# A change to a kernel

A Trainium2 kernel in Tile for eight cores. Each change is traced through the code before it is run; then its result is given, and at the end why.

## The inputs

From the reference program:

~~~python
D_MODEL = 1024
BATCH = 1
SEQ = 512
DEPTH = 1
DEC_BATCH = 1
DEC_SEQ = 1024
PAST_LEN = 128
D_RNN = D_MODEL
N_LRU_HEADS = 8
LRU_BLOCK = D_RNN // N_LRU_HEADS
LRU_C = 8.0
CONV_A_WIDTH = 4
CONV_A_LEFT = 2
D_FNET = D_MODEL // 2
N_FNET_GROUPS = 4
FNET_GROUP = D_FNET // N_FNET_GROUPS
D_FF = 2816
CONV_F_WIDTH = 3
CONV_F_LEFT = 1
N_MOD = 6
RMS_EPS = 1e-6
D_IN = 2 * D_RNN + D_FNET + 2 * D_MODEL
kernel_name = "hybrid_rglru_fnet_convffn_encoder"
_drawn_inputs = setup_float32
def setup_float32(seed: int = 0) -> dict:
    key = jax.random.key(0)
    ks = jax.random.split(key, 32)
    f32 = jnp.float32
    nrm = lambda k, shape, scale: jax.random.normal(k, shape, f32) * scale
    p = jax.random.uniform(ks[13], (DEPTH, 2, D_RNN), f32, 0.9, 0.999)
    return {
        'x_prompt': nrm(ks[0], (BATCH, SEQ, D_MODEL), 1.0),
        'x_sample': nrm(ks[1], (DEC_BATCH, DEC_SEQ, D_MODEL), 1.0),
        'c_prompt': nrm(ks[2], (BATCH, D_MODEL), 1.0),
        'c_sample': nrm(ks[3], (DEC_BATCH, D_MODEL), 1.0),
        'w_ada': nrm(ks[4], (DEPTH, D_MODEL, N_MOD * D_MODEL), D_MODEL ** -0.5),
        'b_ada': nrm(ks[5], (DEPTH, N_MOD * D_MODEL), 0.02),
        'g_pre_mix': 1.0 + nrm(ks[6], (DEPTH, D_MODEL), 0.02),
        'w_in': nrm(ks[7], (DEPTH, D_MODEL, D_IN), D_MODEL ** -0.5),
        'conv_w': nrm(ks[8], (DEPTH, CONV_A_WIDTH, D_RNN), CONV_A_WIDTH ** -0.5),
        'conv_b': nrm(ks[9], (DEPTH, D_RNN), 0.02),
        'w_lru_a': nrm(ks[10], (DEPTH, 2, N_LRU_HEADS, LRU_BLOCK, LRU_BLOCK), LRU_BLOCK ** -0.5),
        'b_lru_a': nrm(ks[11], (DEPTH, 2, D_RNN), 0.02),
        'w_lru_x': nrm(ks[12], (DEPTH, 2, N_LRU_HEADS, LRU_BLOCK, LRU_BLOCK), LRU_BLOCK ** -0.5),
        'b_lru_x': nrm(ks[14], (DEPTH, 2, D_RNN), 0.02),
        'lru_lambda': jnp.log(p) - jnp.log1p(-p),
        'w_a_out': nrm(ks[15], (DEPTH, D_RNN, D_MODEL), D_RNN ** -0.5),
        'w_b_out': nrm(ks[16], (DEPTH, D_FNET, D_MODEL), D_FNET ** -0.5),
        'w_o': nrm(ks[17], (DEPTH, D_MODEL, D_MODEL), D_MODEL ** -0.5),
        'g_post_mix': 1.0 + nrm(ks[18], (DEPTH, D_MODEL), 0.02),
        'g_pre_ffn': 1.0 + nrm(ks[19], (DEPTH, D_MODEL), 0.02),
        'w_up': nrm(ks[20], (DEPTH, D_MODEL, 2 * D_FF), D_MODEL ** -0.5),
        'ffn_conv_w': nrm(ks[21], (DEPTH, CONV_F_WIDTH, 2 * D_FF), CONV_F_WIDTH ** -0.5),
        'ffn_conv_b': nrm(ks[22], (DEPTH, 2 * D_FF), 0.02),
        'w_down': nrm(ks[23], (DEPTH, D_FF, D_MODEL), D_FF ** -0.5),
        'g_post_ffn': 1.0 + nrm(ks[24], (DEPTH, D_MODEL), 0.02),
    }
def setup_float32(seed=0):
    import zlib
    import numpy as np
    out = dict(_drawn_inputs(seed))
    spreads = {}
    factors = {'g_pre_mix': 4.285,
     'conv_b': 2.863,
     'b_lru_a': 8.0,
     'b_lru_x': 8.0,
     'g_post_mix': 5.209,
     'g_pre_ffn': 13.772,
     'ffn_conv_b': 16.051,
     'g_post_ffn': 20.907}
    for name, (base, spread) in spreads.items():
        noise = np.random.default_rng([zlib.crc32(name.encode()), seed]).standard_normal(out[name].shape)
        drawn = base * np.exp(spread * noise) if base else spread * noise
        out[name] = __import__('jax').numpy.asarray(drawn.astype(out[name].dtype))
    for name, factor in factors.items():
        out[name] = (out[name] * factor).astype(out[name].dtype)
    return out
def setup_inputs():
    return {k: jnp.asarray(v).astype(jnp.bfloat16) for k, v in setup_float32(0).items()}
~~~

## The kernel

This version passes the check below. Parts that the changes do not touch are left out, as marked.

~~~python
from contextlib import ExitStack
import ml_dtypes
import numpy as np
# ... lines 4 to 9 stand in the diff
OP = mybir.AluOpType
GROUPS = [list(range(8))]
CORES = ("core_a", "core_b", "hbm")
D = 1024
NS, NP = 1024, 512
WS, WP = NS // 8 + 2, NP // 8 + 2
W = WS + WP
DFF = 2816
NFT = DFF // 128
EPS = 1e-6
# ... lines 20 to 29 left out
def _dft_tables():
    bf = ml_dtypes.bfloat16
    def seq(n, per):
# ... lines 33 to 44 left out
    both = np.concatenate([seq(NS, NS // 8), seq(NP, NP // 8)], 1)
    return both.astype(bf), ch.astype(bf)
# ... lines 47 to 52 left out
    return m.reshape(8 * 128, 4).astype(ml_dtypes.bfloat16)
class InOrder:
    def __init__(self, tc, eng):
        self.tc, self.eng = tc, eng
    def __getattr__(self, name):
        fn = getattr(self.eng, name)
        def call(*args, **kwargs):
            return self.tc.keep_in_program_order(fn(*args, **kwargs))
# ... lines 61 to 68 stand in the diff
    mask_d = nc.inline_tensor(_halo_mask(), name="halo_mask_tbl")
# ... lines 70 to 75 stand in the diff
    with ExitStack() as es:
        const = es.enter_context(tc.sbuf_pool(name="const", bufs=1))
        wts = es.enter_context(tc.sbuf_pool(name="wts", bufs=1))
        mid = es.enter_context(tc.sbuf_pool(name="mid", bufs=1))
        s1es = ExitStack()
        s1 = s1es.enter_context(tc.sbuf_pool(name="s1", bufs=1))
        mm = s1.tile([128, 2, 1536], BF, name="mm")
        gya = s1.tile([128, 1536], BF, name="gya")
        xas = s1.tile([128, NS + 3], BF, name="xas")
        xap = s1.tile([128, NP + 3], BF, name="xap")
# ... lines 86 to 93 stand in the diff
        s0es = ExitStack()
        s0 = s0es.enter_context(tc.sbuf_pool(name="s0", bufs=1))
        crow = const.tile([16, 128], BF, name="crow")
        ACT.dma_start(out=crow[0:8, :], in_=ins["c_sample"][0, :].rearrange("(k p) -> k p", p=128))
        ACT.dma_start(out=crow[8:16, :], in_=ins["c_prompt"][0, :].rearrange("(k p) -> k p", p=128))
        idb = const.tile([128, 128], BF, name="idb")
        ACT.dma_start(out=idb[:], in_=idb_d[:, :])
        lamb = const.tile([128, 2], BF, name="lamb")
        with nc.allow_non_contiguous_dma("two columns"):
            ACT.dma_start(out=lamb[:], in_=ins["lru_lambda"][0, :, :].rearrange("d p -> p d"))
# ... lines 104 to 109 stand in the diff
            in_=wada[0, :, bass.ds(pid * 256, 256)].rearrange("(k p) n -> p k n", p=128),
        )
        xin = []
        for c in range(3):
            t = s0.tile([128, 4, D], BF, name=f"xin{c}")
            xin.append(t)
        def load_x(c, h):
            hs = slice(2 * h, 2 * h + 2)
            SP.dma_start(out=xin[c][:, hs, :],
# ... lines 119 to 121 left out
        v1row = const.tile([56, 128], BF, name="v1row")
        v2row = const.tile([9, 128], BF, name="v2row")
        v3row = const.tile([24, 128], BF, name="v3row")
        POOL.dma_start(out=v1row[0:48, :], in_=ins["b_ada"][0, :].rearrange("(k p) -> k p", p=128))
        POOL.dma_start(out=v1row[48:56, :], in_=ins["g_pre_mix"][0, :].rearrange("(k p) -> k p", p=128))
        idf = const.tile([16, 16], F32, name="idf")
        POOL.dma_start(out=idf[:], in_=idf_d[:, :])
        def win_cols(base, n, at):
            SP.dma_start(
                out=wall[:, :, at : at + n],
                in_=win[0, :, bass.ds(pid * n + base, n)].rearrange("(k p) n -> p k n", p=128),
            )
        load_x(1, 0)
        for t, n in ((xas, NS), (xap, NP)):
            POOL.memset(t[:, 0:2], 0.0)
            POOL.memset(t[:, n + 2 : n + 3], 0.0)
        for gi in range(3):
            for lo, n in ((0, 128), (WS, 64)):
                POOL.memset(send[:, 0:1, gi, lo : lo + 1], 0.0)
# ... lines 141 to 148 stand in the diff
        pt = ps1.enter_context(tc.psum_pool(name="pt", bufs=3))
        pm = ps1.enter_context(tc.psum_pool(name="pm", bufs=4))
        px = ps1.enter_context(tc.psum_pool(name="px", bufs=1))
        POOL.dma_start(out=v2row[0:4, :], in_=ins["conv_w"][0, :, :])
        POOL.dma_start(out=v2row[4:5, :], in_=ins["conv_b"][:, :])
        POOL.dma_start(out=v2row[5:7, :], in_=ins["b_lru_a"][0, :, :])
        POOL.dma_start(out=v2row[7:9, :], in_=ins["b_lru_x"][0, :, :])
        sel = const.tile([2, 2, 128], BF, name="sel")
# ... lines 157 to 162 stand in the diff
        DVE.tensor_scalar(csb[:], csl[:], 0.5, None, OP.mult)
        cps = px.tile([128, 16], BF, name="px")
        PE.transpose(cps[:], csb[:], idb[0:16, 0:16])
# ... lines 166 to 183 stand in the diff
                PE.matmul(mps[:], cTv[:, k, :], wt[:, k, :], start=(k == 0), stop=(k == 7))
            mrow = const.tile([2, n], F32, name=f"mrow{n}")
            DVE.tensor_copy(mrow[:], mps[:])
            for g in gated:
                DVE.tensor_copy(g, mrow[0:1, 0:1])
            with tc.collective(replica_groups=GROUPS, shared_outs=[gathered[:]], sems=1) as cc:
                (recv,) = cc.sems
                inc = cc.remote_dma_broadcast_einops(
                    gathered[:], mrow[:], remote_sem=recv, repeat="R p f -> S (R p) f"
# ... lines 193 to 199 stand in the diff
        DVE.tensor_copy(vT[:], vps[:])
# ... lines 201 to 214 stand in the diff
            in_=wada[0, :, bass.ds(pid * 512 + 2048, 512)].rearrange("(k p) n -> p k n", p=128),
        )
        dft = s1.tile([128, 8 * 2 * WS + 4 * 2 * WP], BF, name="dft")
        SP.dma_start(out=dft[:], in_=dft_d[bass.ds(pid * 128, 128), :])
        dft_s = dft[:, 0 : 8 * 2 * WS].rearrange("p (t n) -> p t n", t=8)
        dft_p = dft[:, 8 * 2 * WS :].rearrange("p (t n) -> p t n", t=4)
        chan = s1.tile([128, 256], BF, name="chan")
        SP.dma_start(out=chan[:], in_=chan_d[:, :])
        xos = s0.tile([128, D], BF, name="xos")
        xop = s0.tile([64, D], BF, name="xop")
        xoh = s0.tile([4, D], BF, name="xoh")
        SP.dma_start(out=xos[:], in_=xs[0, bass.ds(pid * 128, 128), :])
        SP.dma_start(out=xop[:], in_=xp[0, bass.ds(pid * 64, 64), :])
        wA = wts.tile([128, 8, D], BF, name="wA", tag="ta")
        wB = wts.tile([128, 4, D], BF, name="wB", tag="tb")
        wO = wts.tile([128, 8, D], BF, name="wO", tag="to")
        SP.dma_start(out=wA[:], in_=ins["w_a_out"][0].rearrange("(k p) n -> p k n", p=128))
        SP.dma_start(out=wB[:], in_=ins["w_b_out"][0].rearrange("(k p) n -> p k n", p=128))
        SP.dma_start(out=wO[:], in_=ins["w_o"][0].rearrange("(k p) n -> p k n", p=128))
        wup_blocks = [(0, 4), (4, 4), (8, 4), (12, 4), (16, 4), (20, 2)]
        wupv = ins["w_up"][0].rearrange("(k p) n -> p k n", p=128)
        def load_up(pool, b, n):
            t = pool.tile([128, 2, 8, n * 128], BF, name=f"wup{b}", tag=f"up{b}")
            for g in range(2):
                c0 = g * DFF + b * 128
                SP.dma_start(out=t[:, g], in_=wupv[:, :, c0 : c0 + n * 128])
            return t
        ssq = s1.tile([128, 12], F32, name="ssq")
        rln = s1.tile([128, 12], F32, name="rln")
        rstd = s1.tile([128, 12], F32, name="rstd")
        dgp = s0es.enter_context(tc.sbuf_pool(name="dgp", bufs=4))
# ... lines 246 to 252 stand in the diff
                    DVE.scalar_tensor_tensor(mm[:, 1, 0:D], xin[c][:, t, :], 1.0, xin[c][:, t, :],
                                             OP.mult, OP.mult, accum_out=ssq[:, i : i + 1])
            sl = slice(c * 4 + 2 * h, c * 4 + 2 * h + 2)
            ACT.activation(rln[:, sl], ssq[:, sl], AF.Sqrt, scale=1.0 / D, bias=eps_t[:])
            DVE.reciprocal(rstd[:, sl], rln[:, sl])
            for t in range(2 * h, 2 * h + 2):
                i = c * 4 + t
                dg = dgp.tile([128, 128], BF, name="dg")
                DVE.tensor_scalar(dg[:], idb[:], rstd[:, i : i + 1], None, OP.mult)
                for kh in range(2):
                    tp = pt.tile([128, 4, 128], F32, name="tp")
                    for k in range(4):
                        kk = kh * 4 + k
                        PE.matmul(tp[:, k, :], xin[c][:, t, kk * 128 : (kk + 1) * 128], dg[:],
                                  start=True, stop=True)
                    dst = hT[:, kh * 4 : kh * 4 + 4, i * 128 : (i + 1) * 128]
                    if kh == 0:
                        ACT.copy(dst, tp[:])
                    else:
                        DVE.tensor_copy(dst, tp[:])
        norm_half(0, 0)
        norm_half(0, 1)
        mp = px.tile([128, 2, 16], F32, name="px")
        for j in range(2):
            PE.transpose(mp[:, j, :], g1[:, j * 128 : (j + 1) * 128], idf[:])
        mv = mp[:].rearrange("p j (m r s) -> p m s r j", m=2, r=4, s=2)
        shb = const.tile([128, 2, 8], BF, name="shb")
        a1 = const.tile([128, 2, 8], F32, name="a1")
        bview = lambda o: (bada[:, o : o + 8].rearrange("p (r j) -> p r j", j=2)
                           .unsqueeze(1).broadcast_to([128, 2, 4, 2]))
        DVE.tensor_tensor(a1[:].rearrange("p s (r j) -> p s r j", j=2), mv[:, 1], bview(8), OP.add)
        DVE.scalar_tensor_tensor(a1[:], a1[:], 1.0, gpre.unsqueeze(1).broadcast_to([128, 2, 8]),
                                 OP.add, OP.mult)
# ... lines 286 to 295 stand in the diff
                for k in range(8):
                    PE.matmul(ups[:, g, :], wall[:, k, cols[g] : cols[g] + 128], shv[:, k, :],
# ... lines 298 to 310 stand in the diff
                in_=ins[n][0, :].rearrange("(k p) -> k p", p=128),
            )
        POOL.dma_start(out=xoh[0:1, :], in_=xs[0, bass.ds((pid * 128 + 1023) % 1024, 1), :])
        POOL.dma_start(out=xoh[1:2, :], in_=xs[0, bass.ds((pid * 128 + 128) % 1024, 1), :])
        POOL.dma_start(out=xoh[2:3, :], in_=xp[0, bass.ds((pid * 64 + 511) % 512, 1), :])
        POOL.dma_start(out=xoh[3:4, :], in_=xp[0, bass.ds((pid * 64 + 64) % 512, 1), :])
        mask = const.tile([128, 4], BF, name="mask")
        POOL.dma_start(out=mask[:], in_=mask_d[bass.ds(pid * 128, 128), :])
        frow = s1.tile([88, 2, 128], BF, name="frow")
        fcw = ins["ffn_conv_w"]
        POOL.dma_start(out=frow[:, 0, :], in_=fcw[0, 0:2, :].rearrange("t (c p) -> (t c) p", p=128))
        POOL.dma_start(out=frow[0:44, 1, :], in_=fcw[0, 2, :].rearrange("(c p) -> c p", p=128))
        POOL.dma_start(
            out=frow[44:88, 1, :], in_=ins["ffn_conv_b"][0, :].rearrange("(c p) -> c p", p=128)
        )
# ... lines 326 to 332 stand in the diff
            for k in range(8):
                PE.matmul(pa[:], wsel(c)[:, k, 0:128], hT[:, k, c * 512 : (c + 1) * 512],
                          start=(k == 0), stop=(k == 7))
            dstx = xap[:, 2 : 2 + NP] if c == 2 else xas[:, 2 + c * 512 : 2 + (c + 1) * 512]
# ... lines 337 to 349 stand in the diff
        DVE.tensor_copy(vT2[:], vps2[:])
        convw, convb = vT2[:, 0:4], vT2[:, 4:5]
        half_b = const.tile([128, 4], F32, name="half_b")
        DVE.tensor_scalar(half_b[:], vT2[:, 5:9], 0.5, None, OP.mult)
        cdiag = const.tile([128, 4, 128], BF, name="cdiag")
        for t in range(4):
            DVE.tensor_scalar(cdiag[:, t, :], idb[:], convw[:, t : t + 1], None, OP.mult)
        ix = mid.tile([128, 2, 1536], BF, name="ix", tag="yb")
        def lru_conv(c):
            buf, o = (xap, 0) if c == 2 else (xas, c * 512)
            pc = pm.tile([128, 512], F32, name="pm")
            for t in range(4):
                PE.matmul(pc[:], cdiag[:, t, :], buf[:, o + t : o + t + 512],
                          start=(t == 0), stop=(t == 3))
            DVE.tensor_scalar(xc[:, c * 512 : (c + 1) * 512], pc[:], convb, None, OP.add)
        def lru_gates(c):
            cs = slice(c * 512, (c + 1) * 512)
            for g in range(2):
                for d in range(2):
                    pg = pm.tile([128, 512], F32, name="pm")
                    PE.matmul(pg[:], wlru[:, g, d, :], xc[:, cs], start=True, stop=True)
                    dst = thr if g == 0 else thi
                    ACT.activation(dst[:, d, cs], pg[:], AF.Tanh, scale=0.5,
                                   bias=half_b[:, 2 * g + d : 2 * g + d + 1])
            DVE.scalar_tensor_tensor(ix[:, :, cs], thi[:, :, cs], 1.0,
                                     xc[:, cs].unsqueeze(1).broadcast_to([128, 2, 512]),
                                     OP.add, OP.mult)
        aa = thr
        hh = mm
        def lru_decay(cs, n):
            for d in range(2):
                a2 = s1.tile([128, n], F32, name=f"a2{n}")
                ACT.activation(a2[:], thr[:, d, cs], AF.Exp, scale=sp8[:, d : d + 1],
                               bias=sp8[:, d : d + 1])
                DVE.tensor_scalar(mm[:, d, cs], a2[:], 1.0, 1.0, OP.min, OP.subtract)
# ... lines 385 to 391 stand in the diff
                    DVE.tensor_tensor_scan(hh[:, 0, lo:hi], aa[:, 0, lo:hi], ix[:, 0, lo:hi], 0.0,
                                           OP.mult, OP.add)
                else:
                    rev = lambda t: t[:, 1, lo:hi][:, ::-1]
                    DVE.tensor_tensor_scan(rev(hh), rev(aa), rev(ix), 0.0, OP.mult, OP.add)
            DVE.tensor_add(hh[:, 0, lo:hi], hh[:, 0, lo:hi], hh[:, 1, lo:hi])
        norm_half(2, 0)
        proj_xa(0)
        norm_half(2, 1)
# ... lines 401 to 406 stand in the diff
        bias_cols(1, 4)
        DVE.tensor_scalar(hub[:], ub[:, 2:4, :], 0.5, None, OP.mult)
# ... lines 409 to 418 stand in the diff
        lru_conv(2)
        lru_decay(slice(0, NS), NS)
        g2 = const.tile([16, 512], F32, name="g2")
        mod_part(wa2, 512, g2)
        lru_gates(2)
        proj_xb(2)
        lru_decay(slice(NS, NS + NP), NP)
        xT = mid.tile([128, 8, W], BF, name="xT")
        p1 = pt.tile([128, 8, 128], BF, name="tp")
        for k in range(8):
            PE.transpose(p1[:, k, :], xos[:, k * 128 : (k + 1) * 128], idb[:])
        DVE.tensor_copy(xT[:, :, 1:129], p1[:])
        p2 = pt.tile([128, 8, 64], BF, name="tp")
        for k in range(8):
            PE.transpose(p2[:, k, :], xop[:, k * 128 : (k + 1) * 128], idb[0:64, 0:64])
        DVE.tensor_copy(xT[:, :, WS + 1 : WS + 65], p2[:])
        p3 = pt.tile([128, 8, 4], BF, name="tp")
        for k in range(8):
            PE.transpose(p3[:, k, :], xoh[:, k * 128 : (k + 1) * 128], idb[0:4, 0:4])
        DVE.tensor_copy(xT[:, :, 0:1], p3[:, :, 0:1])
        DVE.tensor_copy(xT[:, :, 129:131], p3[:, :, 1:3])
        DVE.tensor_copy(xT[:, :, W - 1 : W], p3[:, :, 3:4])
        s0es.close()
        s1b = s1es.enter_context(tc.sbuf_pool(name="s1b", bufs=1, reuse_waits="tile"))
        xbg = s1b.tile([128, 8, 768], BF, name="xbg")
        with tc.collective(replica_groups=GROUPS, shared_outs=[xbg[:]], sems=1) as cc:
            (recv,) = cc.sems
            inc = cc.remote_dma_broadcast_einops(
# ... lines 447 to 457 stand in the diff
        def win_halo(gi):
            v = send[:, :, gi, :]
            for lo, n in ((0, 128), (WS, 64)):
                POOL.tensor_copy(v[:, 1:8, lo : lo + 1], v[:, 0:7, lo + n : lo + n + 1])
# ... lines 462 to 491 stand in the diff
        DVE.tensor_mul(mp, hh[:, 0, NS:].rearrange("p (b n) -> p b n", n=64),
                       gya[:, NS:].rearrange("p (b n) -> p b n", n=64))
        win_halo(0)
        own = mid.tile([128, 8, 3 * W], BF, name="own", tag="own")
        with tc.collective(replica_groups=GROUPS, shared_outs=[own[:]], sems=1) as cc:
            (recv,) = cc.sems
            inc = cc.remote_dma_broadcast_einops(
                own[:], send[:].rearrange("p b g w -> p b (g w)"), remote_sem=recv,
                rearrange="R p S f -> S p R f")
            POOL.memset(mm[0:1, 0, 0:1], 0.0)
# ... lines 502 to 514 stand in the diff
            pf2 = pm.tile([128, W], F32, name="pm")
            for lo, src, n in ((0, 0, WS), (WS, 2 * WS, WP)):
                for q in range(2):
                    PE.matmul(pf2[:, lo : lo + n], chan[:, q * 128 : (q + 1) * 128],
                              pq[:, m, src + q * n : src + (q + 1) * n],
                              start=(q == 0), stop=(q == 1))
            ACT.copy(FT[:, m, :], pf2[:])
        for m in range(4):
# ... lines 523 to 552 stand in the diff
            pb = pm.tile([128, W], F32, name="pm")
            for k in range(4):
                PE.matmul(pb[:], wB[:, k, j * 128 : (j + 1) * 128], FT[:, k, :],
                          start=(k == 0), stop=(k == 3))
            ACT.copy(yb[:, j, :], pb[:])
        ps1.close()
        s1es.close()
        s2 = es.enter_context(tc.sbuf_pool(name="s2", bufs=1, reuse_waits="tile"))
        wup = {}
        for b, n in wup_blocks:
            wup[b] = load_up(s2, b, n)
        wd = []
        wdv = ins["w_down"][0].rearrange("(k p) n -> p k n", p=128)
        for b, n, pool, tag in ((0, 8, wts, "ta"), (8, 8, wts, "to"), (16, 4, wts, "tb"), (20, 2, s2, "td")):
            t = pool.tile([128, n, D], BF, name=f"wd{b}", tag=tag)
            for i in range(0, n, 4):
                e = min(i + 4, n)
                SP.dma_start(out=t[:, i:e, :], in_=wdv[:, b + i : b + e, :])
            wd += [t[:, i, :] for i in range(n)]
        ps2 = ExitStack()
        pm = ps2.enter_context(tc.psum_pool(name="pm2", bufs=5))
# ... lines 574 to 576 left out
        mg = s2.tile([128, 8, W], BF, name="mg")
        x1 = s2.tile([128, 8, W], BF, name="x1")
        h2 = s2.tile([128, 8, W], BF, name="h2")
        wins = ((0, WS), (WS, WP))
        og = [s2.tile([128, 8, n], BF, name=f"og{gi}", tag=f"og{gi}") for gi, (lo, n) in enumerate(wins)]
        sq = [s2.tile([128, 8, n], BF, name=f"sq{gi}", tag=f"sq{gi}") for gi, (lo, n) in enumerate(wins)]
        def mix_merge(gi):
            lo, n = wins[gi]
            sl = slice(lo, lo + n)
            for j in range(8):
                pa = pm.tile([128, n], F32, name="pm")
                for k in range(8):
                    PE.matmul(pa[:], wA[:, k, j * 128 : (j + 1) * 128], own[:, k, sl],
# ... lines 590 to 592 left out
                DVE.tensor_mul(t2[:], yb[:, j, sl], own[:, j, 2 * W + lo : 2 * W + lo + n])
                DVE.tensor_mul(t1[:], pa[:], own[:, j, W + lo : W + lo + n])
                DVE.tensor_add(mg[:, j, sl], t1[:], t2[:])
        def mix_out(gi):
            lo, n = wins[gi]
            for j in range(8):
                po = pm.tile([128, n], F32, name="pm")
                for k in range(8):
                    PE.matmul(po[:], wO[:, k, j * 128 : (j + 1) * 128], mg[:, k, lo : lo + n],
                              start=(k == 0), stop=(k == 7))
                ACT.activation(sq[gi][:, j, :], po[:], AF.Square)
                if gi:
                    ACT.mul(og[gi][:, j, :], po[:], mo2[:, 0, gi, j : j + 1])
                else:
                    DVE.tensor_scalar(og[gi][:, j, :], po[:], mo2[:, 0, gi, j : j + 1], None, OP.mult)
        def inv_rms(gi, nm):
            lo, n = wins[gi]
# ... lines 610 to 618 left out
        def norm_mix(gi):
            lo, n = wins[gi]
# ... lines 621 to 631 left out
        def norm_ffn(gi):
            lo, n = wins[gi]
            r2 = inv_rms(gi, "rb")
            for h in range(2):
# ... lines 636 to 638 left out
                for j in range(4 * h, 4 * h + 4):
                    sc, sh = mo2[:, 2, gi, j : j + 1], mo2[:, 1, gi, j : j + 1]
                    if j in (2, 3, 5):
                        ACT.activation(h2[:, j, lo : lo + n], og[gi][:, j, :], AF.Identity,
                                       scale=sc, bias=sh)
# ... lines 644 to 650 left out
        def up_tile(b, i, lo, n):
            ct = b + i
            res = []
            for g in range(2):
                pu = pm.tile([128, n], F32, name="pm")
# ... lines 656 to 660 left out
                ACT.activation(t0[:], pu[:, 1 : n - 1], AF.Identity,
                               scale=fv[:, 0, 44 + ci : 45 + ci], bias=fv[:, 1, 44 + ci : 45 + ci])
                DVE.scalar_tensor_tensor(t0[:], pu[:, 0 : n - 2], fv[:, 0, ci : ci + 1], t0[:],
                                         OP.mult, OP.add)
                DVE.scalar_tensor_tensor(t0[:], pu[:, 2:n], fv[:, 1, ci : ci + 1], t0[:],
                                         OP.mult, OP.add)
                res.append(t0)
            gl = wk.tile([128, n - 2], BF, name="gl")
            ACT.activation(gl[:], res[1][:], AF.Gelu_apprx_tanh)
            DVE.tensor_mul(f[:, ct, lo : lo + n - 2], res[0][:], gl[:])
# ... lines 671 to 690 left out
        for gi, (lo, n) in enumerate(((0, 128), (WS, 64))):
            xr = s2.tile([n, D], BF, name=f"x1t{gi}")
            q1 = pr.tile([n, D], BF, name="pr")
            for k in range(8):
                PE.transpose(q1[:, k * 128 : (k + 1) * 128], x1[:, k, lo + 1 : lo + 1 + n], idb[:])
            ACT.copy(xr[:], q1[:])
            x1t.append(xr)
        toks = ((0, 128), (WS, 64))
        fg = [s2.tile([128, 8, n], BF, name=f"fg{gi}", tag=f"og{gi}") for gi, (lo, n) in enumerate(toks)]
        fq = [s2.tile([128, 8, n], BF, name=f"fq{gi}", tag=f"sq{gi}") for gi, (lo, n) in enumerate(toks)]
        qt = [None, None]
        ss = [None, None]
        def down_cols(gi, j):
            lo, n = toks[gi]
            pd = pm.tile([128, n], F32, name="pm")
            for k in range(NFT):
                PE.matmul(pd[:], wd[k][:, j * 128 : (j + 1) * 128], f[:, k, lo : lo + n],
                          start=(k == 0), stop=(k == NFT - 1))
            DVE.tensor_scalar(fg[gi][:, j, :], pd[:], mo2[:, 3, gi, j : j + 1], None, OP.mult)
            ACT.activation(fq[gi][:, j, :], pd[:], AF.Square)
        def tail_cols(gi, j):
            n = toks[gi][1]
            if j == 0:
                qt[gi] = pr.tile([n, D], BF, name="pr")
                ss[gi] = ps.tile([n, 1], F32, name="ps")
            PE.matmul(ss[gi][:], fq[gi][:, j, :], ones_b[:, 0:1], start=(j == 0), stop=(j == 7))
            PE.transpose(qt[gi][:, j * 128 : (j + 1) * 128], fg[gi][:, j, :], idb[:])
# ... lines 718 to 744 stand in the diff
~~~

## The check

Each version is built for the chip and then run in the instruction-level simulator with its race detector on. The run must end, and the outputs must be finite and agree with the reference within bounds. A version can fail by a data race, a semaphore race, a deadlock, NaN or inf, wrong values, a read of memory that it has not written, or a refusal by the build. The simulator fills memory that was never written with NaN and refuses most reads of bytes that still belong to an earlier tile. Tile gives a tile its slot at its first write; tiles of one tag take their slots in the order in which the code first writes them, while other ready work may be reordered; a deadlock over slots is found when the kernel is built.

## Change 1, to the kernel above

~~~diff
--- before.py
+++ after.py
@@ -4,6 +4,11 @@
 import concourse.bass as bass
 import concourse.tile as tile
 from concourse import mybir
+from concourse.replica_groups import (
+    CoreAddress,
+    get_dma_mask_from_physical,
+    logical_to_physical_core_id,
+)
 BF = mybir.dt.bfloat16
 F32 = mybir.dt.float32
 AF = mybir.ActivationFunctionType
@@ -61,8 +66,8 @@
         return call
 def kernel(tc: tile.TileContext, ins: dict, outs: list) -> None:
     nc = tc.nc
-    DVE, ACT, SP = nc.vector, nc.scalar, nc.sync
-    PE, POOL = InOrder(tc, nc.tensor), InOrder(tc, nc.gpsimd)
+    DVE, ACT = nc.vector, nc.scalar
+    PE, POOL, SP = InOrder(tc, nc.tensor), InOrder(tc, nc.gpsimd), InOrder(tc, nc.sync)
     dft_np, chan_np = _dft_tables()
     dft_d = nc.inline_tensor(dft_np, name="dft_seq_tbl")
     chan_d = nc.inline_tensor(chan_np, name="dft_chan_tbl")
@@ -70,6 +75,7 @@
     idb_d = nc.inline_tensor(np.eye(128).astype(ml_dtypes.bfloat16), name="ident_b_tbl")
     idf_d = nc.inline_tensor(np.eye(16).astype(np.float32), name="ident_f_tbl")
     pid = nc.partition_id()
+    grp, odd = pid // 2, pid % 2
     xs, xp = ins["x_sample"], ins["x_prompt"]
     wada, win = ins["w_ada"], ins["w_in"]
     xsrc = [xs[0, 0:512, :], xs[0, 512:1024, :], xp[0, :, :]]
@@ -86,8 +92,8 @@
         xc = s1.tile([128, 1536], BF, name="xc")
         wlru = s1.tile([128, 2, 2, 128], BF, name="wlru")
         hT = s1.tile([128, 8, 1536], BF, name="hT")
-        wall = s1.tile([128, 8, 576], BF, name="wall")
-        ws = s1.tile([128, 8, 576], BF, name="ws")
+        wall = s1.tile([128, 8, 640], BF, name="wall")
+        ws = s1.tile([128, 8, 640], BF, name="ws")
         thr = mid.tile([128, 2, 1536], F32, name="thr", tag="own")
         thi = s1.tile([128, 2, 1536], BF, name="thi")
         send = s1.tile([128, 8, 3, W], BF, name="send")
@@ -104,6 +110,7 @@
         warm = const.tile([1, 1], F32, name="warm")
         DVE.memset(warm[:], 0.0)
         ACT.activation(warm[:], warm[:], AF.Tanh)
+        warm2 = const.tile([1, 1], F32, name="warm2")
         wa1 = s0.tile([128, 8, 256], BF, name="wa1")
         SP.dma_start(
             out=wa1[:],
@@ -141,8 +148,6 @@
                 POOL.memset(send[:, 7:8, gi, lo + n + 1 : lo + n + 2], 0.0)
         ones_b = const.tile([128, 128], BF, name="ones_b")
         POOL.memset(ones_b[:], 1.0)
-        neghalf = const.tile([128, 8], F32, name="neghalf")
-        POOL.memset(neghalf[:], -0.5)
         eps_t = const.tile([128, 1], F32, name="eps_t")
         POOL.memset(eps_t[:], EPS)
         ps1 = ExitStack()
@@ -157,6 +162,7 @@
         POOL.tensor_copy(sel[:], idb[0:2, 0:2].unsqueeze(2).broadcast_to([2, 2, 128]))
         csig = const.tile([16, 128], F32, name="csig")
         ACT.activation(csig[:], crow[:], AF.Tanh, scale=0.5)
+        ACT.activation(warm2[:], csig[0:1, 0:1], AF.Sqrt, scale=0.0)
         csl = const.tile([16, 128], F32, name="csl")
         DVE.scalar_tensor_tensor(csl[:], csig[:], 1.0, crow[:], OP.add, OP.mult)
         csb = const.tile([16, 128], BF, name="csb")
@@ -166,18 +172,6 @@
         cT = const.tile([128, 16], BF, name="cT")
         DVE.tensor_copy(cT[:], cps[:])
         cTv = cT[:].rearrange("p (s k) -> p k s", s=2)
-        sp4 = const.tile([128, 2], F32, name="sp4")
-        sp8 = const.tile([128, 2], F32, name="sp8")
-        spt = const.tile([128, 2], F32, name="spt")
-        spm = const.tile([128, 2], F32, name="spm")
-        DVE.tensor_scalar(spm[:], lamb[:], -1.0, 0.0, OP.mult, OP.max)
-        spa = const.tile([128, 2], F32, name="spa")
-        DVE.scalar_tensor_tensor(spa[:], spm[:], -2.0, lamb[:], OP.mult, OP.subtract)
-        ACT.activation(spt[:], spa[:], AF.Exp)
-        ACT.activation(spt[:], spt[:], AF.Ln, bias=1.0)
-        DVE.tensor_add(spt[:], spt[:], spm[:])
-        DVE.tensor_scalar(sp4[:], spt[:], -4.0, None, OP.mult)
-        DVE.tensor_scalar(sp8[:], spt[:], -8.0, None, OP.mult)
         def mod_part(wt, n, gathered, gated=()):
             mps = px.tile([2, n], F32, name="px")
             for k in range(8):
@@ -193,7 +187,7 @@
                 )
                 cc.wait_inc(recv, inc, acquire=[gathered[:]])
         g1 = const.tile([16, 256], F32, name="g1")
-        mod_part(wa1, 256, g1, gated=(xin[1][0:1, 2, 0:1], wall[0:1, 0, 0:1]))
+        mod_part(wa1, 256, g1, gated=(xin[1][0:1, 2, 0:1],))
         vT = const.tile([128, 56], F32, name="vT")
         vps = px.tile([128, 56], BF, name="px")
         PE.transpose(vps[:], v1row[:], idb[0:56, 0:56])
@@ -201,14 +195,17 @@
         bada, gpre = vT[:, 0:48], vT[:, 48:56]
         load_x(1, 1)
         win_cols(0, 128, 0)
-        win_cols(2048, 64, 128)
+        SP.dma_start(
+            out=wall[:, :, 128:256],
+            in_=win[0, :, bass.ds(grp * 128 + 2048, 128)].rearrange("(k p) n -> p k n", p=128),
+        )
         load_x(2, 0)
         load_x(2, 1)
         SP.dma_start(out=wlru[:, 0], in_=ins["w_lru_a"][0, :, 0].rearrange("d i j -> i d j"))
         SP.dma_start(out=wlru[:, 1], in_=ins["w_lru_x"][0, :, 0].rearrange("d i j -> i d j"))
-        win_cols(2560, 128, 320)
-        win_cols(1024, 128, 192)
-        win_cols(3584, 128, 448)
+        win_cols(2560, 128, 384)
+        win_cols(1024, 128, 256)
+        win_cols(3584, 128, 512)
         wa2 = s0.tile([128, 8, 512], BF, name="wa2")
         SP.dma_start(
             out=wa2[:],
@@ -246,7 +243,7 @@
         def norm_half(c, h):
             for t in range(2 * h, 2 * h + 2):
                 i = c * 4 + t
-                if i not in (3, 5, 7):
+                if i not in (1, 3, 5, 7):
                     ACT.activation(mm[:, 0, 0:D], xin[c][:, t, :], AF.Square,
                                    accum_out=ssq[:, i : i + 1])
                 else:
@@ -286,10 +283,10 @@
         DVE.tensor_tensor(shb[:].rearrange("p s (r j) -> p s r j", j=2), mv[:, 0], bview(0), OP.add)
         shv = shb[:].rearrange("p s k -> p k s")
         for k in range(8):
-            DVE.tensor_scalar(ws[:, k, 0:192], wall[:, k, 0:192], a1[:, 0, k : k + 1], None, OP.mult)
+            DVE.tensor_scalar(ws[:, k, 0:256], wall[:, k, 0:256], a1[:, 0, k : k + 1], None, OP.mult)
         ub = const.tile([128, 4, 2], F32, name="ub")
         hub = const.tile([128, 2, 2], F32, name="hub")
-        cols = (0, 192, 320, 448)
+        cols = (0, 256, 384, 512)
         def bias_cols(g0, g1):
             ups = px.tile([128, 4, 2], F32, name="px")
             for g in range(g0, g1):
@@ -298,13 +295,13 @@
                               start=(k == 0), stop=(k == 7))
             DVE.tensor_copy(ub[:, g0:g1, :], ups[:, g0:g1, :])
         bias_cols(0, 1)
-        rps = pm.tile([2, 64], F32, name="pm")
+        rps = pm.tile([2, 128], F32, name="pm")
         for k in range(8):
-            PE.matmul(rps[:], shv[:, k, :], wall[:, k, 128:192], start=(k == 0), stop=(k == 7))
-        xbrow = const.tile([2, 64], BF, name="xbrow")
+            PE.matmul(rps[:], shv[:, k, :], wall[:, k, 128:256], start=(k == 0), stop=(k == 7))
+        xbrow = const.tile([2, 128], BF, name="xbrow")
         DVE.tensor_copy(xbrow[:], rps[:])
         for k in range(8):
-            POOL.tensor_scalar(wall[:, k, 0:192], wall[:, k, 0:192], a1[:, 1, k : k + 1], None, OP.mult)
+            POOL.tensor_scalar(wall[:, k, 0:256], wall[:, k, 0:256], a1[:, 1, k : k + 1], None, OP.mult)
         for i, n in enumerate(["g_post_mix", "g_pre_ffn", "g_post_ffn"]):
             POOL.dma_start(
                 out=v3row[8 * i : 8 * i + 8, :],
@@ -326,7 +323,7 @@
         wsel = lambda c: wall if c == 2 else ws
         norm_half(1, 0)
         norm_half(1, 1)
-        xbo = s1.tile([128, 12, 64], BF, name="xbo")
+        xbo = s1.tile([128, 6, 128], BF, name="xbo")
         def proj_xa(c):
             seq = 1 if c == 2 else 0
             pa = pm.tile([128, 512], F32, name="pm")
@@ -337,13 +334,14 @@
             ACT.activation(dstx, pa[:], AF.Identity, bias=ub[:, 0, seq : seq + 1])
         def proj_xb(c):
             seq = 1 if c == 2 else 0
-            pb = pm.tile([128, 4, 64], F32, name="pm")
-            for t in range(4):
+            pb = pm.tile([128, 2, 128], F32, name="pm")
+            for t in range(2):
                 PE.matmul(pb[:, t, :], sel[:, seq, :], xbrow[:], start=True, stop=False)
                 for k in range(8):
-                    PE.matmul(pb[:, t, :], hT[:, k, (c * 4 + t) * 128 : (c * 4 + t + 1) * 128],
-                              wsel(c)[:, k, 128:192], start=False, stop=(k == 7))
-            DVE.tensor_copy(xbo[:, c * 4 : c * 4 + 4, :], pb[:])
+                    PE.matmul(pb[:, t, :],
+                              hT[:, k, bass.ds(odd * 128 + (c * 4 + 2 * t) * 128, 128)],
+                              wsel(c)[:, k, 128:256], start=False, stop=(k == 7))
+            DVE.tensor_copy(xbo[:, c * 2 : c * 2 + 2, :], pb[:])
         vT2 = const.tile([128, 9], F32, name="vT2")
         vps2 = px.tile([128, 9], BF, name="px")
         PE.transpose(vps2[:], v2row[:], idb[0:9, 0:9])
@@ -385,7 +383,6 @@
                 ACT.activation(aa[:, d, cs], thr[:, d, cs], AF.Exp, scale=sp4[:, d : d + 1],
                                bias=sp4[:, d : d + 1])
         def lru_scan(lo, hi):
-            ACT.activation(mm[:, :, lo:hi], mm[:, :, lo:hi], AF.Sqrt, scale=-0.25)
             for d in range(2):
                 DVE.tensor_mul(ix[:, d, lo:hi], ix[:, d, lo:hi], mm[:, d, lo:hi])
                 if d == 0:
@@ -401,6 +398,18 @@
         proj_xa(1)
         lru_conv(0)
         proj_xb(0)
+        sp4 = const.tile([128, 2], F32, name="sp4")
+        sp8 = const.tile([128, 2], F32, name="sp8")
+        spt = const.tile([128, 2], F32, name="spt")
+        spm = const.tile([128, 2], F32, name="spm")
+        DVE.tensor_scalar(spm[:], lamb[:], -1.0, 0.0, OP.mult, OP.max)
+        spa = const.tile([128, 2], F32, name="spa")
+        DVE.scalar_tensor_tensor(spa[:], spm[:], -2.0, lamb[:], OP.mult, OP.subtract)
+        ACT.activation(spt[:], spa[:], AF.Exp)
+        ACT.activation(spt[:], spt[:], AF.Ln, bias=1.0)
+        DVE.tensor_add(spt[:], spt[:], spm[:])
+        DVE.tensor_scalar(sp4[:], spt[:], -4.0, None, OP.mult)
+        DVE.tensor_scalar(sp8[:], spt[:], -8.0, None, OP.mult)
         lru_gates(0)
         proj_xa(2)
         lru_conv(1)
@@ -409,10 +418,10 @@
         for s, t in ((0, ws), (1, wall)):
             for k in range(8):
                 if s:
-                    POOL.tensor_scalar(t[:, k, 192:576], wall[:, k, 192:576], a1[:, s, k : k + 1],
+                    POOL.tensor_scalar(t[:, k, 256:640], wall[:, k, 256:640], a1[:, s, k : k + 1],
                                        None, OP.mult)
                 else:
-                    DVE.tensor_scalar(t[:, k, 192:576], wall[:, k, 192:576], a1[:, s, k : k + 1],
+                    DVE.tensor_scalar(t[:, k, 256:640], wall[:, k, 256:640], a1[:, s, k : k + 1],
                                       None, OP.mult)
         proj_xb(1)
         lru_gates(1)
@@ -447,11 +456,6 @@
                 xbg[:], xbo[:].rearrange("p t c -> p (t c)"), remote_sem=recv,
                 repeat="R p f -> S p R f")
             cc.wait_inc(recv, inc, acquire=[xbg[:]])
-        xbc = s1b.tile([128, 4, 12, 128], BF, name="xbc")
-        xbv = xbg[:].rearrange("p (m r) (t c) -> p m t r c", r=2, c=64)
-        for m in range(4):
-            for r in range(2):
-                POOL.tensor_copy(xbc[:, m, :, r * 64 : r * 64 + 64], xbv[:, m, :, r, :])
         def win_views(gi):
             v = send[:, :, gi, :]
             return v[:, :, 1 : 1 + 128], v[:, :, WS + 1 : WS + 65]
@@ -462,30 +466,59 @@
                 POOL.tensor_copy(v[:, 0:7, lo + n + 1 : lo + n + 2], v[:, 1:8, lo + 1 : lo + 2])
         def proj_rest(gi, c):
             seq = 1 if c == 2 else 0
-            pp = pm.tile([128, 512], F32, name="pm")
-            wc = (192, 320, 448)[gi]
+            pp = (pt if gi == 0 else pm).tile([128, 512], F32, name=("tp" if gi == 0 else "pm"))
+            wc = (256, 384, 512)[gi]
             for k in range(8):
                 PE.matmul(pp[:], wsel(c)[:, k, wc : wc + 128], hT[:, k, c * 512 : (c + 1) * 512],
                           start=(k == 0), stop=(k == 7))
             if gi == 0:
-                ACT.activation(gya[:, c * 512 : (c + 1) * 512], pp[:], AF.Gelu_apprx_tanh,
-                               bias=ub[:, 1, seq : seq + 1])
+                tc.keep_in_program_order(
+                    ACT.activation(gya[:, c * 512 : (c + 1) * 512], pp[:], AF.Gelu_apprx_tanh,
+                                   bias=ub[:, 1, seq : seq + 1]))
             else:
                 ms, mp = win_views(gi)
                 dst = mp if c == 2 else ms[:, c * 4 : c * 4 + 4, :]
                 n = 64 if c == 2 else 128
-                ACT.activation(dst, pp[:].rearrange("p (b n) -> p b n", n=n), AF.Tanh, scale=0.5,
-                               bias=hub[:, gi - 1, seq : seq + 1])
+                tc.keep_in_program_order(
+                    ACT.activation(dst, pp[:].rearrange("p (b n) -> p b n", n=n), AF.Tanh, scale=0.5,
+                                   bias=hub[:, gi - 1, seq : seq + 1]))
                 DVE.tensor_scalar(dst, dst, 0.5, 0.5, OP.mult, OP.add)
+        for lo, hi in ((0, NS), (NS, NS + NP)):
+            tc.keep_in_program_order(
+                ACT.activation(mm[:, :, lo:hi], mm[:, :, lo:hi], AF.Sqrt, scale=-0.25))
         lru_scan(0, NS)
         lru_scan(NS, NS + NP)
         for c in range(3):
-            proj_rest(1, c)
-        win_halo(1)
-        for gi in (0, 2):
+            proj_rest(0, c)
+        for gi in (1, 2):
             for c in range(3):
                 proj_rest(gi, c)
-        win_halo(2)
+            win_halo(gi)
+            if gi == 1:
+                vT3 = const.tile([128, 24], F32, name="vT3")
+                vps3 = px.tile([128, 24], BF, name="px")
+                PE.transpose(vps3[:], v3row[:], idb[0:24, 0:24])
+                DVE.tensor_copy(vT3[:], vps3[:])
+                gpost, gpre2, gpost2 = (vT3[:, 8 * i : 8 * i + 8] for i in range(3))
+                mp2 = px.tile([128, 4, 16], F32, name="px")
+                for j in range(4):
+                    PE.transpose(mp2[:, j, :], g2[:, j * 128 : (j + 1) * 128], idf[:])
+                mv2 = mp2[:].rearrange("p j (m r s) -> p m s r j", m=4, r=2, s=2)
+                mo2 = const.tile([128, 4, 2, 8], F32, name="mo2")
+                for m in range(4):
+                    DVE.tensor_tensor(
+                        mo2[:, m].rearrange("p s (r j) -> p s r j", j=4), mv2[:, m],
+                        bada[:, 16 + 8 * m : 24 + 8 * m].rearrange("p (r j) -> p r j", j=4)
+                        .unsqueeze(1).broadcast_to([128, 2, 2, 4]), OP.add)
+                both = lambda v: v.unsqueeze(1).broadcast_to([128, 2, 8])
+                DVE.tensor_mul(mo2[:, 0], mo2[:, 0], both(gpost))
+                DVE.scalar_tensor_tensor(mo2[:, 2], mo2[:, 2], 1.0, both(gpre2), OP.add, OP.mult)
+                DVE.tensor_mul(mo2[:, 3], mo2[:, 3], both(gpost2))
+                fv = const.tile([128, 2, 88], F32, name="fv")
+                for i in range(2):
+                    fp = px.tile([128, 88], BF, name="px")
+                    PE.transpose(fp[:], frow[:, i, :], idb[0:88, 0:88])
+                    DVE.tensor_copy(fv[:, i, :], fp[:])
         ms, mp = win_views(0)
         DVE.tensor_mul(ms, hh[:, 0, 0:NS].rearrange("p (b n) -> p b n", n=128),
                        gya[:, 0:NS].rearrange("p (b n) -> p b n", n=128))
@@ -502,13 +535,15 @@
             cc.wait_inc(recv, inc, acquire=[own[:]])
         pq = s1b.tile([128, 4, 2 * W], BF, name="pq")
         FT = mid.tile([128, 4, W], BF, name="FT")
+        def xbs(m, t):
+            return xbg[:, 2 * m + t % 2, (t // 2) * 128 : (t // 2 + 1) * 128]
         def dft_seq(m):
             pf = pm.tile([128, 2 * W], F32, name="pm")
             for t in range(8):
-                PE.matmul(pf[:, 0 : 2 * WS], xbc[:, m, t, :], dft_s[:, t, :],
+                PE.matmul(pf[:, 0 : 2 * WS], xbs(m, t), dft_s[:, t, :],
                           start=(t == 0), stop=(t == 7))
             for t in range(4):
-                PE.matmul(pf[:, 2 * WS :], xbc[:, m, 8 + t, :], dft_p[:, t, :],
+                PE.matmul(pf[:, 2 * WS :], xbs(m, 8 + t), dft_p[:, t, :],
                           start=(t == 0), stop=(t == 3))
             DVE.tensor_copy(pq[:, m, :], pf[:])
         def dft_chan(m):
@@ -523,30 +558,6 @@
             dft_seq(m)
             if m:
                 dft_chan(m - 1)
-        vT3 = const.tile([128, 24], F32, name="vT3")
-        vps3 = px.tile([128, 24], BF, name="px")
-        PE.transpose(vps3[:], v3row[:], idb[0:24, 0:24])
-        DVE.tensor_copy(vT3[:], vps3[:])
-        gpost, gpre2, gpost2 = (vT3[:, 8 * i : 8 * i + 8] for i in range(3))
-        mp2 = px.tile([128, 4, 16], F32, name="px")
-        for j in range(4):
-            PE.transpose(mp2[:, j, :], g2[:, j * 128 : (j + 1) * 128], idf[:])
-        mv2 = mp2[:].rearrange("p j (m r s) -> p m s r j", m=4, r=2, s=2)
-        mo2 = const.tile([128, 4, 2, 8], F32, name="mo2")
-        for m in range(4):
-            DVE.tensor_tensor(
-                mo2[:, m].rearrange("p s (r j) -> p s r j", j=4), mv2[:, m],
-                bada[:, 16 + 8 * m : 24 + 8 * m].rearrange("p (r j) -> p r j", j=4)
-                .unsqueeze(1).broadcast_to([128, 2, 2, 4]), OP.add)
-        both = lambda v: v.unsqueeze(1).broadcast_to([128, 2, 8])
-        DVE.tensor_mul(mo2[:, 0], mo2[:, 0], both(gpost))
-        DVE.scalar_tensor_tensor(mo2[:, 2], mo2[:, 2], 1.0, both(gpre2), OP.add, OP.mult)
-        DVE.tensor_mul(mo2[:, 3], mo2[:, 3], both(gpost2))
-        fv = const.tile([128, 2, 88], F32, name="fv")
-        for i in range(2):
-            fp = px.tile([128, 88], BF, name="px")
-            PE.transpose(fp[:], frow[:, i, :], idb[0:88, 0:88])
-            DVE.tensor_copy(fv[:, i, :], fp[:])
         dft_chan(3)
         yb = mid.tile([128, 8, W], BF, name="yb", tag="yb")
         for j in range(8):
@@ -718,27 +729,51 @@
         def finish(gi):
             n = toks[gi][1]
             rr = s2.tile([n, 1], F32, name=f"rr{gi}")
-            DVE.tensor_scalar(rr[:], ss[gi][:], 1.0 / D, EPS, OP.mult, OP.add)
-            POOL.tensor_tensor(rr[:], rr[:], neghalf[0:n, 0:1], OP.pow)
+            ACT.activation(rr[:], ss[gi][:], AF.Sqrt, scale=1.0 / D, bias=eps_t[0:n])
+            DVE.reciprocal(rr[:], rr[:])
             y = s2.tile([n, D], BF, name=f"y{gi}")
             DVE.scalar_tensor_tensor(y[:], qt[gi][:], rr[:], x1t[gi][:], OP.mult, OP.add)
-            yall = s2.tile([n, 8, D], BF, name=f"yall{gi}", tag=("up0", "up4")[gi])
-            with tc.collective(replica_groups=GROUPS, shared_outs=[yall[:]], sems=1) as cc:
-                (recv,) = cc.sems
-                inc = cc.remote_dma_broadcast_einops(yall[:], y[:], remote_sem=recv,
-                                                     repeat="R p f -> S p R f")
-                cc.wait_inc(recv, inc, acquire=[yall[:]])
-            SP.dma_start(out=outs[1 - gi][0].rearrange("(r p) d -> p r d", p=n), in_=yall[:])
-        for j in range(8):
-            down_cols(0, j)
-            if j:
-                tail_cols(0, j - 1)
-        down_cols(1, 0)
-        tail_cols(0, 7)
-        finish(0)
-        for j in range(1, 8):
-            down_cols(1, j)
-            tail_cols(1, j - 1)
-        tail_cols(1, 7)
-        finish(1)
+            return y
+        yall = [s2.tile([n, 8, D], BF, name=f"yall{gi}", tag=("up0", "up4")[gi])
+                for gi, (lo, n) in enumerate(toks)]
+        def route(arm, r):
+            first = arm.logical - arm.logical % 8
+            dst = logical_to_physical_core_id(first, arm.node_id_4)
+            src = logical_to_physical_core_id(first + r, arm.node_id_4)
+            return get_dma_mask_from_physical(src, dst), CoreAddress.from_physical(dst)
+        def to_rank0(cc, gi, y):
+            for arm in tc.SwitchCoreId([mybir.EngineType.Pool]):
+                r = arm.logical % 8
+                if r:
+                    mask, to = route(arm, r)
+                    cc.remote_dma(yall[gi][:, r, :], y[:], remote_sem=cc.sems[gi], pid=to.pnc,
+                                  routing_id=to.rid, dma_engine_mask=mask)
+                else:
+                    if gi == 0:
+                        cc.wait_entry_barrier(synchronizes=[])
+                    total = sum(route(arm, q)[0].bit_count() for q in range(1, 8))
+                    cc.wait_inc(cc.sems[gi], total, acquire=[yall[gi][:, 1:8, :]])
+        def store(gi, y):
+            n = toks[gi][1]
+            rows = outs[1 - gi][0].rearrange("(r p) d -> p r d", p=n)
+            SP.dma_start(out=rows[:, 0, :], in_=y[:])
+            SP.dma_start(out=rows[:, 1:8, :], in_=yall[gi][:, 1:8, :])
+        with tc.collective(replica_groups=GROUPS, shared_outs=[t[:] for t in yall], sems=2) as cc:
+            for j in range(8):
+                down_cols(0, j)
+                if j:
+                    tail_cols(0, j - 1)
+            down_cols(1, 0)
+            tail_cols(0, 7)
+            y0 = finish(0)
+            for j in range(1, 8):
+                down_cols(1, j)
+                tail_cols(1, j - 1)
+            tail_cols(1, 7)
+            y1 = finish(1)
+            for gi, y in enumerate((y0, y1)):
+                to_rank0(cc, gi, y)
+        with tc.If(nc.sync.partition_id() == 0):
+            store(0, y0)
+            store(1, y1)
         ps2.close()
~~~

### Trace

1. The hunks, in order.
- Imports add `CoreAddress`, `get_dma_mask_from_physical` and `logical_to_physical_core_id`.
- `SP` becomes `InOrder`. New names are `grp, odd = pid // 2, pid % 2`.
- `wall` and `ws` grow from 576 to 640 columns. `warm2` is added and `neghalf` removed.
- A Sqrt activation on `csig` is added. The `sp4`/`sp8` block moves to just before `lru_gates(0)`.
- `mod_part(wa1, ...)` no longer gates `wall`.
- The FNet load is 128 columns by `grp`; the column offsets become 0, 128, 256, 384, 512.
- `norm_half` sends i = 1 to DVE. `rps`, `xbrow`, `xbo` and `proj_xb` change to 128 channels over half the token tiles.
- `lru_scan` loses its Sqrt, which moves ahead of both scans in kept order. `xbc` is removed.
- `proj_rest(0, c)` uses the `tp` tag. Gelu now precedes Tanh. The `vT3`/`mo2`/`fv` block moves up.
- `xbs` reads `xbg` directly.
- `finish` uses ACT Sqrt and DVE reciprocal. The outputs go to rank 0 alone through `remote_dma`, two semaphores, and a store in `tc.If`.

2. Does an in-order SP queue close a cycle? The order is `wa1`, x tiles, `load_x(1, 0)`, `load_x(1, 1)`, `wall`, x tiles, `wlru`, the rest of `wall`, `wa2`, `dft`, `chan`, `xos`, `xop`, `wA`, `wB`, `wO`, the `wup` blocks, `wd`, the stores. `load_x(1, 1)` waits for the gate write into `xin[1]`. That needs `wa1` and `cT`; `wa1` is ahead on SP, and `cT` comes from ACT's `crow` and `idb`. The `wup` loads reuse s1 space, whose readers need only earlier loads. `wd` on tags ta and to waits for the mix matmuls, which need `wA` and `wO`, and on tag tb for the `yb` matmuls, which need `wB`, all ahead. Every wait points backwards, so no cycle forms. Dropping the `wall` gate removes only a delay: those loads write a tile with no earlier access.

3. Space: `wall` and `ws` each gain 1024 bytes while s0 is open, so the peak needs a sum. In bytes per partition, each tile rounded to 32:
- wts: 16384 + 8192 + 16384 = 40960.
- mid: 12288 (`thr`/`own`) + 6144 (`ix`/`yb`) + 3136 + 1568 = 23136.
- s1: mm 6144, gya 3072, xas 2080, xap 1056, xc 3072, wlru 1024, hT 24576, wall 10240, ws 10240, thi 6144, send 9408, dft 5216, chan 512, three statistics 192, frow 512, xbo 1536, a2 4096 + 2048, giving 91168.
- s0: 4096 + 24576 + 8192 + three 2048 + dgp 1024 = 44032.
- const, with `warm2` and the wider `xbrow`, without `neghalf`: about 12704.

The total is 212000. The Trainium skill's SBUF page gives about 208 KiB usable, leaving under 1,000 bytes while s0 is open. It fits, narrowly. Later `s1b` holds 12288 + 3136, far below s0's 44032.

4. Are the column ranges consistent? The loads fill 0:128, 128:256, 384:512, 256:384 and 512:640, which covers 640. `cols = (0, 256, 384, 512)` and `wc = (256, 384, 512)` match. The source columns for `grp` = 3 are 2432 to 2559, inside the FNet range 2048 to 2559. `bias_cols(1, 4)` and `rps` read raw `wall` before the in-place POOL scalings of 256:640 and 0:256 respectively, and `ws` takes its copies first too. The ranges agree.

5. `proj_xb` reads `hT[:, k, bass.ds(odd * 128 + (c * 4 + 2 * t) * 128, 128)]`. For c=0, t=0 the offset is 0 or 128; for c=1, t=0 it is 512 or 640; for c=2, t=1 it is 1280 or 1408, ending at 1536. Could the register offset miss a wait? `proj_xa(c)` reads all of `hT[:, k, c*512:(c+1)*512]` earlier on in-order PE for each c, and `hT` is not written afterwards. Every byte reachable through `odd` has therefore already been waited for by PE. The stationary operand is [128, 128] and the output `pb[:, t, :]` is [128, 128] in one bank. The t=1 group starts after the t=0 group is complete. Its `start=True` clears bits and not data, as the skill's PSUM page states, so the first sum survives.

6. Does `xbs` select the right tile? Local slot c*2+t of core 2m+odd holds token tile c*4+2t+odd, for channels m*128 to m*128+127. `xbg[:, 2 * m + t % 2, (t // 2) * 128 : ...]` inverts this. Tile 0 maps to core 2m, slot 0. Tile 7 maps to core 2m+1, slot 3. Prompt tile 11 maps to core 2m+1, slot 5, columns 640:768. The broadcast width stays 6*128 = 768. PE's read of `xbg` follows `cc.wait_inc(recv, inc, acquire=[xbg[:]])`. `xbrow` [2, 128] supplies the bias for the same channels.

7. Recurrence order: `lru_decay` writes `mm` for both ranges before the two Sqrt calls. Both Sqrt calls are traced before the scans, which overwrite `hh = mm`. Since min(a2, 1) - 1 is at most 0, scale -0.25 leaves a nonnegative argument. `sp4` and `sp8` are written before the first `lru_decay`, and the closure reads them at the call. No NaN source appears.

8. PSUM slots: pt 3 + pm 4 + px 1 = 8 banks. The three gelu tiles rotate through the `tp` slots after `p1`, `p2` and `p3`, whose DVE readers are independent of later ACT work. Kept ACT order Sqrt, Gelu, Tanh agrees with PE order gi = 0, 1, 2, so no ACT instruction needs a matmul behind one waiting for its slot. `vps3`, `mp2` and both `fp` tiles rotate through the single `px` slot, with DVE readers in between. Their inputs `v3row`, `g2`, `bada` and `frow` were produced earlier, and nothing between the old and new positions writes them. The `g2` collective precedes the wait, identically on all cores.

9. The tail: ACT reads `ss[gi]` from PSUM with an SBUF bias `eps_t[0:n]` of [n, 1], which is legal. The reciprocal gives 1/sqrt(ss/D + eps), matching the removed pow of -0.5. In `warm2`, scale 0 gives the square root of 0.

10. `yall` uses tags up0 and up4, 8*1024*2 = 16384 bytes each, equal to 2*8*512*2 for `wup`. Those weights are read by `up_tile` before the collective opens, so no cycle exists with work inside the collective. Rank r writes `yall[gi][:, r, :]` on rank 0, r = 1..7, at disjoint rows. Row 0 stays unwritten, but `store` takes row 0 from `y` and reads only `yall[gi][:, 1:8, :]`.

11. Can one semaphore be met by the wrong increments? `cc.sems[0]` and `cc.sems[1]` separate the two transfers. Rank 0 waits for `total`, the sum of bit counts over q = 1..7, using the same `route` as the senders, so only the full sum passes. A partial value would prove nothing, as the skill's DMA page warns; none is used. Rank 0 calls `wait_entry_barrier` once, at gi=0. How `remote_dma` in the other arms consumes the entry barrier, and whether each mask bit adds one, is library behaviour not printed. The printed counts do not conflict.

12. The store: `tc.If(nc.sync.partition_id() == 0)` holds only SP DMAs. Rank 0's rows `[:, 0, :]` and `[:, 1:8, :]` cover both outputs. Other ranks no longer write `outs`. Whether the check reads every core's copy is not visible; the printed code treats rank 0 as the owner. Kept SP order into the `If` block also points only backwards.

13. Weighing: no certain fault was met. The riskiest new access is rank 0's read of `yall[gi][:, 1:8, :]`, closed by `cc.wait_inc(cc.sems[gi], total, acquire=[yall[gi][:, 1:8, :]])`. The remaining doubt is the unseen collective library, the rank-0-only output, and the narrow fit in SBUF. The forecast is a pass.

Verdict before the run: it passes the check (chance of passing: 72 in 100).

### Result

The version passed the check.

## Why change 1 passed

A near version read memory that it had not written, or went out of bounds:

~~~text
concourse.bass_interp.WorkerFailure: Worker process crashed during simulation: 2 (exit code 1), 3 (exit code 1), 4 (exit code 1), 5 (exit code 1), 6 (exit code 1), 7 (exit code 1)
Worker 2 raised RuntimeError: Attempt to read data for sbuf tensor yall0_2375 (id: 236) accessed memory that's potentially conflicting with
- wup0_1088 (line 234, id: 97)
(The other workers' errors are in this exception's `raised`, and on stderr.)
~~~

From that version to this one:

~~~diff
--- before.py
+++ after.py
@@ -774,4 +774,6 @@
             for gi, y in enumerate((y0, y1)):
                 to_rank0(cc, gi, y)
-                store(gi, y)
+        with tc.If(nc.sync.partition_id() == 0):
+            store(0, y0)
+            store(1, y1)
         ps2.close()
~~~

The new tail could most easily break in the store. Only rank 0 receives: the arms with `r` nonzero push `y` into `yall[gi][:, r, :]` on rank 0, and nothing writes ranks 1 to 7's own `yall` tiles. Those tiles share tags with the up weights (`tag=("up0", "up4")[gi]`), so on such a core a read of `yall[gi][:, 1:8, :]` meets the earlier weights' bytes.

`with tc.If(nc.sync.partition_id() == 0):` keeps both `store` calls on the one core that received. The near version ran `store(gi, y)` on every core, inside the collective. Workers 2 to 7 are listed as crashed, and worker 2's message names the pair: `yall0_2375` against `wup0_1088`. Rank 0, which is worker 1, is not listed; nor is worker 8, and the message does not say why worker 8 is missing. The refusal rule comes from the check and the message; who writes comes from the code.

On rank 0 the store is ordered too. `cc.wait_inc(...)` holds no engine; it makes later accesses of its `acquire` rows wait. A reader after the join waits for the largest total over the arms, so the SP store inside the `If` waits for all seven senders. Row 0, which nobody sends, is taken from `y`. The chip is not run.

The trace in hindsight. The forecast was right. The real risk was only half closed. Step 10 noted "Row 0 stays unwritten" and matched the 16384-byte slots, but did not add that rows 1 to 7 also stay unwritten on ranks 1 to 7. Step 12 cited the `If` for the writes to `outs`, not for the reads it removes. Step 13 named rank 0's read as the riskiest, where the near version crashed on workers 2 to 7.

The pass settles the doubts of steps 11 to 13 for the simulator: the counts are met, an output held by rank 0 alone is accepted, and the kernel fits. Step 3's sum recounts to 212000. Step 2's start of the SP order and step 10's claim about `up_tile` lean on left-out lines.

To carry over. When an all-core broadcast becomes a push to one rank, check that each later read of the receive tile runs only on a core that received or itself wrote those bytes, since elsewhere the tile's slot can still hold an earlier tile, as here the up weights.
